# A change to a kernel

A Trainium2 kernel in Tile. Each change is traced through the code before it is run; then its result is given, and at the end why.

## The inputs

From the reference program:

~~~python
D_MODEL = 2048
BATCH = 1
SEQ = 256
DEPTH = 1
CHUNK = 64
Q_BLOCK = 128
ATT_HEADS = 4
ATT_HEAD_DIM = 128
ATT_V_DIM = 2 * ATT_HEAD_DIM
ATT_WIDTH = ATT_HEADS * ATT_V_DIM
ROPE_THETA = 10000.0
CONV_CH = D_MODEL - ATT_WIDTH
CONV_WIDTH = 31
QK_COLS = ATT_HEADS * 2 * ATT_HEAD_DIM
IN_COLS = 2 * QK_COLS + ATT_WIDTH + 2 * CONV_CH
MIX_WIDTH = ATT_WIDTH + CONV_CH
FFN_HIDDEN = int(math.ceil(8 * D_MODEL / 3 / 256) * 256)
EPS = 1e-6
LN_EPS = 1e-5
kernel_name = "hybrid_diffattn_conformerconv_block"
_drawn_inputs = setup_inputs
def setup_inputs(seed: int = 0) -> dict:
    key = jax.random.key(seed)
    ks = jax.random.split(key, 20)
    f32 = jnp.float32
    L = DEPTH
    d = ATT_HEAD_DIM
    nrm = lambda k, shape, s: jax.random.normal(k, shape, f32) * s
    return {
        "x": jax.random.normal(ks[0], (BATCH, SEQ, D_MODEL), f32),
        "norm1_g": 1.0 + nrm(ks[1], (L, D_MODEL), 0.02),
        "w_in": nrm(ks[2], (L, D_MODEL, IN_COLS), D_MODEL ** -0.5),
        "q_norm_g": 1.0 + nrm(ks[3], (L, d), 0.02),
        "k_norm_g": 1.0 + nrm(ks[4], (L, d), 0.02),
        "lambda_q1": nrm(ks[5], (L, d), 0.1),
        "lambda_k1": nrm(ks[6], (L, d), 0.1),
        "lambda_q2": nrm(ks[7], (L, d), 0.1),
        "lambda_k2": nrm(ks[8], (L, d), 0.1),
        "subln_g": 1.0 + nrm(ks[9], (L, ATT_V_DIM), 0.02),
        "conv_w": nrm(ks[10], (L, CONV_WIDTH, 1, CONV_CH), CONV_WIDTH ** -0.5),
        "conv_b": nrm(ks[11], (L, CONV_CH), 0.02),
        "conv_ln_g": 1.0 + nrm(ks[12], (L, CONV_CH), 0.02),
        "conv_ln_b": nrm(ks[13], (L, CONV_CH), 0.02),
        "w_out": nrm(ks[14], (L, MIX_WIDTH, D_MODEL), MIX_WIDTH ** -0.5),
        "norm2_g": 1.0 + nrm(ks[15], (L, D_MODEL), 0.02),
        "w_gate": nrm(ks[16], (L, D_MODEL, FFN_HIDDEN), D_MODEL ** -0.5),
        "w_up": nrm(ks[17], (L, D_MODEL, FFN_HIDDEN), D_MODEL ** -0.5),
        "w_down": nrm(ks[18], (L, FFN_HIDDEN, D_MODEL), FFN_HIDDEN ** -0.5),
    }
def setup_inputs(seed=0):
    import zlib
    import numpy as np
    out = dict(_drawn_inputs(seed))
    spreads = {}
    factors = {'norm1_g': 2.857,
     'q_norm_g': 5.88,
     'k_norm_g': 5.66,
     'lambda_k2': 3.823,
     'subln_g': 5.333,
     'conv_b': 3.369,
     'conv_ln_g': 6.362,
     'conv_ln_b': 7.004,
     'norm2_g': 4.373}
    for name, (base, spread) in spreads.items():
        noise = np.random.default_rng([zlib.crc32(name.encode()), seed]).standard_normal(out[name].shape)
        drawn = base * np.exp(spread * noise) if base else spread * noise
        out[name] = __import__('jax').numpy.asarray(drawn.astype(out[name].dtype))
    for name, factor in factors.items():
        out[name] = (out[name] * factor).astype(out[name].dtype)
    return out
~~~

## The kernel

This version passes the check below.

~~~python
import math
from collections import deque
from contextlib import ExitStack
import numpy as np
import concourse.bass as bass
import concourse.tile as tile
from concourse import mybir
from concourse.masks import make_identity
from concourse._compat import with_exitstack
F32 = mybir.dt.float32
F32R = mybir.dt.float32r
AF = mybir.ActivationFunctionType
ALU = mybir.AluOpType
AX = mybir.AxisListType
P = 128
D = 2048
S = 256
NM = S // P
CHUNK = 64
H = 4
DH = 128
E = 2 * DH
CC = 1024
NCT = CC // P
W = 31
FF = 5632
KD = D // P
N = 512
EPS = 1e-6
LN_EPS = 1e-5
LAMBDA_INIT = 0.8 - 0.6 * math.exp(0.0)
THETA = 10000.0
MASKED = -3.0e38
ROWS = (("norm1_g", "g1", KD), ("norm2_g", "g2", KD), ("subln_g", "sg", 2),
        ("conv_b", "cb", NCT), ("conv_ln_g", "lg", NCT), ("conv_ln_b", "lb", NCT))
VECS = ("q_norm_g", "k_norm_g", "lambda_q1", "lambda_k1", "lambda_q2", "lambda_k2")
NR = sum(n for _, _, n in ROWS)
AT = {key: sum(n for _, _, n in ROWS[:i]) for i, (_, key, _) in enumerate(ROWS)}
NK = 2
WARM = 14
DEBUG = 1
AHEAD = 3
RAW_BUFS = 5
HL_BUFS = 4
KTILE_US = 1.29
TAP_US = 0.396
LO_US = 0.568
FGROUPS = (6, 5)
def rope_constants():
    inv = np.float32(THETA) ** (-np.arange(0, DH, 2, dtype=np.float32) / np.float32(DH))
    ang = np.arange(S, dtype=np.float32)[:, None] * inv[None, :].astype(np.float32)
    c, s = np.cos(ang), np.sin(ang)
    return np.ascontiguousarray(
        np.stack([np.concatenate([c, c], -1), np.concatenate([-s, s], -1)], 1).astype(np.float32)
    )
@with_exitstack
def tile_block(
    ctx: ExitStack,
    tc: tile.TileContext,
    x, w_in, conv_w, w_out, w_gate, w_up, w_down, gains, vecs, rope, out,
):
    nc = tc.nc
    PSUM = bass.MemoryType.PSUM
    act, dve, pool, pe, sp = nc.scalar, nc.vector, nc.gpsimd, nc.tensor, nc.sync
    const = ctx.enter_context(tc.tile_pool(name="const", bufs=1))
    lhs = ctx.enter_context(tc.tile_pool(name="lhs", bufs=KD))
    wp = ctx.enter_context(tc.tile_pool(name="wp", bufs=4))
    small = ctx.enter_context(tc.tile_pool(name="small", bufs=4))
    prestack = ExitStack()
    pre = prestack.enter_context(tc.tile_pool(name="pre", bufs=2))
    acc_ps = ctx.enter_context(tc.tile_pool(name="acc", bufs=4, space=PSUM))
    aux_ps = ctx.enter_context(tc.tile_pool(name="aux", bufs=4, space=PSUM))
    h = [const.tile([P, D], F32, tag=f"h{m}", name=f"h{m}") for m in range(NM)]
    ident = const.tile([P, P], F32, tag="ident", name="ident")
    make_identity(nc, ident)
    neghalf = const.tile([P, 8], F32, tag="neghalf", name="neghalf")
    pool.memset(neghalf, -0.5)
    warm = aux_ps.tile([P, N], F32, tag="aux", name="ps_warm")
    for _ in range(WARM):
        pe.transpose(warm[:, :P], ident, ident)
    rows = const.tile([NR, P], F32, tag="rows", name="rows")
    act.dma_start(out=rows, in_=gains)
    act.copy(small.tile([P, 8], F32, tag="rsq", name="first"), neghalf)
    cols = const.tile([P, NR], F32, tag="cols", name="cols")
    def gain_columns():
        ps = aux_ps.tile([P, N], F32, tag="aux", name="ps_cols")
        pe.transpose(ps[:, :NR], rows, ident[:NR, :NR])
        act.copy(cols, ps[:, :NR])
    def col(key, k):
        return cols[:, AT[key] + k : AT[key] + k + 1]
    cw = const.tile([P, NCT, W], F32, tag="cw", name="cw")
    gcs = {}
    neg_lam = const.tile([P, 1], F32, tag="neg_lam", name="neg_lam")
    cw_rows = [pre.tile([W, N], F32, tag="va", name="cw_rows") for _ in range(CC // N)]
    rt = pre.tile([P, NM, 2, DH], F32, tag="vb", name="rt")
    gb = pre.tile([P, 2, DH], F32, tag="p1", name="gb")
    lamv = pre.tile([P, 4, DH], F32, tag="vc", name="lamv")
    for i in range(CC // N):
        pool.dma_start(out=cw_rows[i], in_=conv_w.rearrange("o w i c -> (o w i) c")[:, i * N : (i + 1) * N])
    for t, v in ((gb, vecs[:2]), (lamv, vecs[2:])):
        pool.dma_start(out=t, in_=v.rearrange("(o v) d -> o v d", o=1).to_broadcast(list(t.shape)))
    pool.dma_start(out=rt, in_=rope.rearrange("(m p) c d -> p m c d", p=P))
    def late_constants():
        pw = aux_ps.tile([P, N], F32, tag="aux", name="ps_cw")
        for ct in range(NCT):
            pe.transpose(pw[:, ct * W : (ct + 1) * W], cw_rows[ct * P // N][:, ct * P % N : ct * P % N + P], ident[:W, :W])
        act.copy(cw.rearrange("p c w -> p (c w)"), pw[:, : NCT * W])
        yield
        pool.tensor_scalar(cols[:, AT["sg"] : AT["sg"] + 2], cols[:, AT["sg"] : AT["sg"] + 2],
                           1.0 - LAMBDA_INIT, 0.0, ALU.mult, ALU.add)
        pool.tensor_scalar(gb[:, 0, :], gb[:, 0, :], 1.0 / math.sqrt(DH), 0.0, ALU.mult, ALU.add)
        hd = DH // 2
        for i, key in enumerate("qk"):
            for m in range(NM):
                t = const.tile([P, 2, DH], F32, tag=f"gcs{key}{m}", name=f"gcs{key}{m}")
                pool.tensor_tensor(t[:, 0, :], rt[:, m, 0, :], gb[:, i, :], ALU.mult)
                pool.tensor_tensor(t[:, 1, :hd], rt[:, m, 1, :hd], gb[:, i, hd:], ALU.mult)
                pool.tensor_tensor(t[:, 1, hd:], rt[:, m, 1, hd:], gb[:, i, :hd], ALU.mult)
                gcs[key, m] = t
        lp = pre.tile([P, 2, DH], F32, tag="att", name="lp")
        for i in range(2):
            pool.tensor_tensor(lp[:, i, :], lamv[:, 2 * i, :], lamv[:, 2 * i + 1, :], ALU.mult)
        for _ in range(4):
            yield
        ls = const.tile([P, 2], F32, tag="ls", name="ls")
        dve.tensor_reduce(ls, lp, AX.X, ALU.add)
        yield
        le = const.tile([P, 2], F32, tag="le", name="le")
        act.activation(le, ls, AF.Exp)
        pool.tensor_tensor(neg_lam, le[:, 1:2], le[:, 0:1], ALU.subtract)
        pool.tensor_scalar(neg_lam, neg_lam, 1.0, -LAMBDA_INIT, ALU.mult, ALU.add)
    def rsqrt_mean(dst, ss, n, eps):
        k = dst.shape[-1]
        t = small.tile([P, 8], F32, tag="rsq", name="rsq")
        pool.tensor_scalar(t[:, :k], ss, 1.0 / n, eps, ALU.mult, ALU.add)
        pool.tensor_tensor(dst, t[:, :k], neghalf[:, :k], ALU.pow)
    def lhs_pair(pfx, k):
        hi = lhs.tile([P, S], F32R, tag="lhi", name=f"{pfx}hi{k}")
        lo = lhs.tile([P, S], F32R, tag="llo", name=f"{pfx}lo{k}")
        return hi, lo
    def split_scaled(pair, src, scale):
        hi, lo = pair
        act.activation(hi, src, AF.Copy, scale=scale)
        dve.scalar_tensor_tensor(lo, src, scale, hi.bitcast(F32), ALU.mult, ALU.subtract)
    running = []
    def start(gen):
        running.append(gen)
    def resume():
        for g in list(running):
            if next(g, StopIteration) is StopIteration:
                running.remove(g)
    side = deque()
    credit = [0.0]
    def spend(us):
        credit[0] -= us
    def run_side():
        credit[0] = min(credit[0] + KTILE_US, KTILE_US)
        while side and credit[0] > 0:
            us, fn = side.popleft()
            spend(us)
            fn()
    chunks = []
    before = {}
    def block(w, c0, ks, xs, done=None, bkey=None, first=True, last=True):
        ks = list(ks)
        bkey = bkey if bkey is not None else ("b", len(chunks))
        for i in range(0, len(ks), NK):
            part = ks[i : i + NK]
            end = i + NK >= len(ks)
            chunks.append(dict(w=w, k0=part[0], nk=len(part), c0=c0, xs=xs, bkey=bkey,
                               first=first and i == 0, last=last and end, done=done if end else None))
    def split_chunk(fine, w, k0, nk, c0, **_):
        raw = wp.tile([P, NK, N], F32, tag="raw", name="raw", bufs=RAW_BUFS)
        parts = [(c0, N)] if isinstance(c0, int) else c0
        o = 0
        for c, n in parts:
            sp.dma_start(out=raw[:, :nk, o : o + n],
                         in_=w[k0 * P : (k0 + nk) * P, c : c + n].rearrange("(k p) n -> p k n", p=P))
            o += n
        hi = wp.tile([P, NK, N], F32R, tag="whi", name="whi", bufs=HL_BUFS)
        lo = wp.tile([P, NK, N], F32R, tag="wlo", name="wlo", bufs=HL_BUFS)
        step = 1 if fine else nk
        for j in range(0, nk, step):
            js = slice(j, j + step)
            act.copy(hi[:, js, :], raw[:, js, :])
            dve.tensor_tensor(lo[:, js, :], raw[:, js, :], hi[:, js, :].bitcast(F32), ALU.subtract)
        spend(LO_US * nk)
        return hi, lo
    def operand(xs, k):
        while (pair := xs(k)) is None:
            if DEBUG: print("late", k, len(side))
            while side:
                side.popleft()[1]()
            resume()
        return pair
    accs = {}
    def multiply(c, hi, lo):
        key = c["bkey"]
        if c["first"]:
            accs[key] = [acc_ps.tile([P, N], F32, tag="acc", name="acc") for _ in range(NM)]
        ps = accs[key]
        nk = c["nk"]
        for j in range(nk):
            xhi, xlo = operand(c["xs"], c["k0"] + j)
            for m in range(NM):
                ms = slice(m * P, (m + 1) * P)
                pe.matmul(ps[m], xhi[:, ms], hi[:, j, :], start=c["first"] and j == 0, stop=False)
                pe.matmul(ps[m], xlo[:, ms], hi[:, j, :], start=False, stop=False)
        resume()
        run_side()
        for m in range(NM):
            ms = slice(m * P, (m + 1) * P)
            for j in range(nk):
                xhi, _ = operand(c["xs"], c["k0"] + j)
                pe.matmul(ps[m], xhi[:, ms], lo[:, j, :], start=False, stop=c["last"] and j == nk - 1)
        resume()
        run_side()
        if c["done"]:
            start(c["done"](ps))
    def run_chunks():
        ready = deque()
        n = len(chunks)
        i = 0
        for t in range(n):
            while i < min(n, t + 1 + lead(t)):
                if i in before:
                    before[i]()
                ready.append(split_chunk(i < 2, **chunks[i]))
                i += 1
            multiply(chunks[t], *ready.popleft())
        while running:
            resume()
    xT = {}
    rstd1 = [const.tile([P, 1], F32, tag=f"rstd1_{m}", name=f"rstd1_{m}") for m in range(NM)]
    ss1 = [small.tile([P, KD // NK], F32, tag=f"ss1_{m}", name=f"ss1_{m}", bufs=1) for m in range(NM)]
    def square_sum(src, accum, **kw):
        junk = pre.tile([P, N], F32, tag="junk", name="junk", bufs=1)
        act.activation(junk[:, : src.shape[-1]], src, AF.Square, accum_out=accum, **kw)
    def x_load(c):
        cs = slice(c * NK * P, (c + 1) * NK * P)
        for m in range(NM):
            sp.dma_start(out=h[m][:, cs], in_=x[m * P : (m + 1) * P, cs])
    def x_chunk(c):
        for k in range(c * NK, (c + 1) * NK):
            ps = aux_ps.tile([P, N], F32, tag="aux", name="ps_x")
            for m in range(NM):
                pe.transpose(ps[:, m * P : (m + 1) * P], h[m][:, k * P : (k + 1) * P], ident)
            xT[k] = lhs_pair("x", k)
            split_scaled(xT[k], ps[:, :S], col("g1", k))
    def x_squares():
        for c in range(KD // NK):
            while len(xT) < (c + 1) * NK:
                yield
            for m in range(NM):
                square_sum(h[m][:, c * NK * P : (c + 1) * NK * P], ss1[m][:, c : c + 1])
            yield
        for m in range(NM):
            ss = small.tile([P, 1], F32, tag="ss1", name="ss1")
            dve.tensor_reduce(ss, ss1[m], AX.X, ALU.add)
            rsqrt_mean(rstd1[m], ss, D, EPS)
    NB = N // P
    HN = N // 2
    upad = [pre.tile([P, NB, S + W - 1], F32, tag=f"upad{b}", name=f"upad{b}", bufs=1) for b in range(CC // N)]
    for b in range(CC // N):
        pool.memset(upad[b][:, :, : W - 1], 0.0)
    y = pre.tile([P, NCT, S], F32, tag="y", name="y", bufs=1)
    def glu_done(b, ps):
        yield
        sig = []
        for m in range(NM):
            sig.append(pre.tile([P, HN], F32, tag="p1", name="sig"))
            act.activation(sig[m], ps[m][:, :HN], AF.Sigmoid, scale=rstd1[m])
        yield
        yield
        us = []
        for m in range(NM):
            u = pre.tile([P, HN], F32, tag="wt", name="u")
            dve.scalar_tensor_tensor(u, ps[m][:, HN:], rstd1[m], sig[m], ALU.mult, ALU.mult)
            us.append(u)
        spend(0.25)
        yield
        yield
        pt = aux_ps.tile([P, 2, S], F32, tag="aux", name="ps_u")
        for j in range(2):
            for m in range(NM):
                pe.transpose(pt[:, j, m * P : (m + 1) * P], us[m][:, j * P : (j + 1) * P], ident)
        c0 = 2 * b
        act.copy(upad[c0 // NB][:, c0 % NB : c0 % NB + 2, W - 1 :], pt)
        yield
        for k in range(W):
            for ct in (c0, c0 + 1):
                side.append((TAP_US, lambda k=k, ct=ct: tap(k, ct)))
        if b % 2:
            side.append((0.0, lambda: start(conv_back(b // 2))))
    def tap(k, ct):
        src = upad[ct // NB][:, ct % NB, k : k + S]
        wk = cw[:, ct, k : k + 1]
        if k == 0:
            dve.tensor_scalar(y[:, ct, :], src, wk, col("cb", ct), ALU.mult, ALU.add)
        else:
            dve.scalar_tensor_tensor(y[:, ct, :], src, wk, y[:, ct, :], ALU.mult, ALU.add)
    ytok = {}
    stats = [small.tile([P, 2, dve.BN_STATS_DIM], F32, tag=f"stats{m}", name=f"stats{m}", bufs=1) for m in range(NM)]
    mixc = {}
    mixa = {}
    def conv_back(b):
        pts = []
        for m in range(NM):
            pt = aux_ps.tile([P, N], F32, tag="aux", name="ps_y")
            for i in range(NB):
                pe.transpose(pt[:, i * P : (i + 1) * P], y[:, b * NB + i, m * P : (m + 1) * P], ident)
            pts.append(pt)
        yield
        for m in range(NM):
            dve.bn_stats(stats[m][:, b, :], pts[m])
            yt = upad[b].rearrange("p c s -> p (c s)")[:, m * N : (m + 1) * N]
            act.copy(yt, pts[m])
            ytok[m, b] = yt
        spend(0.3)
        if b == 0:
            return
        yield
        lnr, lnb = [], []
        for m in range(NM):
            mv = small.tile([P, 2], F32, tag="mv", name="mv")
            dve.bn_aggr(mv, stats[m].rearrange("p a b -> p (a b)"))
            r = small.tile([P, 1], F32, tag="lnr", name="lnr")
            rsqrt_mean(r, mv[:, 1:2], 1.0, LN_EPS)
            nmr = small.tile([P, 1], F32, tag="lnb", name="lnb")
            pool.tensor_tensor(nmr, mv[:, 0:1], r, ALU.mult)
            pool.tensor_scalar(nmr, nmr, -1.0, 0.0, ALU.mult, ALU.add)
            lnr.append(r)
            lnb.append(nmr)
        yield
        yield
        for b in range(2):
            for m in range(NM):
                act.activation(ytok[m, b], ytok[m, b], AF.Identity, bias=lnb[m], scale=lnr[m])
            yield
        for b in range(2):
            for t in range(NB // 2):
                pt = aux_ps.tile([P, 2, S], F32, tag="aux", name="ps_ln")
                for j in range(2):
                    i = 2 * t + j
                    for m in range(NM):
                        pe.transpose(pt[:, j, m * P : (m + 1) * P], ytok[m, b][:, i * P : (i + 1) * P], ident)
                for j in range(2):
                    ct = b * NB + 2 * t + j
                    z = pre.tile([P, S], F32, tag="z", name="z")
                    act.activation(z, pt[:, j, :], AF.Silu, bias=col("lb", ct), scale=col("lg", ct))
                    hi = pre.tile([P, S], F32R, tag="mchi", name=f"mchi{ct}", bufs=NCT)
                    lo = pre.tile([P, S], F32R, tag="mclo", name=f"mclo{ct}", bufs=NCT)
                    act.copy(hi, z)
                    dve.tensor_tensor(lo, z, hi.bitcast(F32), ALU.subtract)
                    mixc[ct] = (hi, lo)
                spend(0.7)
                yield
    v_sb = [pre.tile([P, H * E], F32, tag=f"v{m}", name=f"v{m}", bufs=1) for m in range(NM)]
    qkT = {key: pre.tile([P, 2 * H, S], F32, tag=f"{key}T", name=f"{key}T", bufs=1) for key in "qk"}
    def qk_done(key, b, ps):
        G = N // DH
        yield
        fs = []
        for m in range(NM):
            ss = small.tile([P, G], F32, tag="ssq", name="ssq")
            for j in range(G):
                square_sum(ps[m][:, j * DH : (j + 1) * DH], ss[:, j : j + 1], scale=rstd1[m])
            f = small.tile([P, G], F32, tag="fq", name="fq")
            rsqrt_mean(f, ss, DH, EPS)
            pool.tensor_scalar(f, f, rstd1[m], 0.0, ALU.mult, ALU.add)
            fs.append(f)
            yield
        yield
        for m in range(NM):
            qn = pre.tile([P, G, DH], F32, tag="va", name="qn")
            for j in range(G):
                act.activation(qn[:, j, :], ps[m][:, j * DH : (j + 1) * DH], AF.Copy, scale=fs[m][:, j : j + 1])
            yield
            t1 = pre.tile([P, G, DH], F32, tag="vb", name="t1")
            t2 = pre.tile([P, G, DH], F32, tag="vc", name="t2")
            tab = gcs[key, m]
            hd = DH // 2
            bc = lambda ap, n: ap.unsqueeze(1).to_broadcast([P, G, n])
            dve.tensor_tensor(t1, qn, bc(tab[:, 0, :], DH), ALU.mult)
            dve.tensor_tensor(t2[:, :, :hd], qn[:, :, hd:], bc(tab[:, 1, :hd], hd), ALU.mult)
            dve.tensor_tensor(t2[:, :, hd:], qn[:, :, :hd], bc(tab[:, 1, hd:], hd), ALU.mult)
            dve.tensor_tensor(t1, t1, t2, ALU.add)
            spend(1.65)
            yield
            yield
            pt = aux_ps.tile([P, G, P], F32, tag="aux", name="ps_qk")
            for j in range(G):
                pe.transpose(pt[:, j, :], t1[:, j, :], ident)
            act.copy(qkT[key][:, b * G : (b + 1) * G, m * P : (m + 1) * P], pt)
        if key == "q":
            yield
            for hd in (2 * b, 2 * b + 1):
                start(attend_scores(hd))
                yield
                yield
    wTs = {}
    def attend_scores(hd):
        scs = []
        for m in range(NM):
            L = (m + 1) * P
            sc = aux_ps.tile([P, 2, S], F32, tag="aux", name="ps_s")
            for c in range(2):
                g = 2 * hd + c
                pe.matmul(sc[:, c, :L], qkT["q"][:, g, m * P : (m + 1) * P], qkT["k"][:, g, :L],
                          start=True, stop=True)
            scs.append(sc)
        yield
        prs, sms = [], []
        for m in range(NM):
            L = (m + 1) * P
            sc = scs[m]
            dve.memset(sc[:CHUNK, :, L - CHUNK : L], MASKED)
            nmx = small.tile([P, 2], F32, tag="nmx", name="nmx")
            dve.tensor_reduce(nmx, sc[:, :, :L], AX.X, ALU.max, negate=True)
            pr = pre.tile([P, 2, S], F32, tag="pr", name="pr", bufs=4)
            sm = small.tile([P, 2], F32, tag="sm", name="sm")
            for c in range(2):
                act.activation(pr[:, c, :L], sc[:, c, :L], AF.Exp, bias=nmx[:, c : c + 1],
                               accum_out=sm[:, c : c + 1])
            prs.append(pr)
            sms.append(sm)
        spend(0.1)
        yield
        yield
        rs, a1s = [], []
        for m in range(NM):
            r = small.tile([P, 2], F32, tag="r", name="r")
            dve.reciprocal(r, sms[m])
            a1 = small.tile([P, 1], F32, tag="a1", name="a1")
            pool.tensor_tensor(a1, r[:, 1:2], neg_lam, ALU.mult)
            rs.append(r)
            a1s.append(a1)
        spend(0.3)
        yield
        p1s = []
        for m in range(NM):
            L = (m + 1) * P
            p1 = pre.tile([P, S], F32, tag="p1", name="p1")
            act.activation(p1[:, :L], prs[m][:, 1, :L], AF.Copy, scale=a1s[m])
            p1s.append(p1)
        yield
        wts = []
        for m in range(NM):
            L = (m + 1) * P
            wt = pre.tile([P, S], F32, tag="wt", name="wt")
            dve.scalar_tensor_tensor(wt[:, :L], prs[m][:, 0, :L], rs[m][:, 0:1], p1s[m][:, :L], ALU.mult, ALU.add)
            wts.append(wt)
        spend(0.4)
        yield
        pt = aux_ps.tile([P, 3, P], F32, tag="aux", name="ps_wt")
        pe.transpose(pt[:, 0, :], wts[0][:, :P], ident)
        pe.transpose(pt[:, 1, :], wts[1][:, :P], ident)
        pe.transpose(pt[:, 2, :], wts[1][:, P:], ident)
        wT = qkT["q"][:, 2 * hd : 2 * hd + 2, :].rearrange("p g s -> p (g s)")[:, : 3 * P].rearrange("p (k s) -> p k s", k=3)
        act.copy(wT, pt)
        wTs[hd] = wT
    def v_done(b, ps):
        yield
        for m in range(NM):
            act.activation(v_sb[m][:, b * N : (b + 1) * N], ps[m], AF.Copy, scale=rstd1[m])
        yield
        for hd in (2 * b, 2 * b + 1):
            start(attend_values(hd))
            yield
    def attend_values(hd):
        while hd not in wTs:
            yield
        wT = wTs.pop(hd)
        os_, rs, atts = [], [], []
        for m in range(NM):
            o = aux_ps.tile([P, N], F32, tag="aux", name="ps_o")
            for k in range(m + 1):
                pe.matmul(o[:, :E], wT[:, (0 if m == 0 else 1 + k), :], v_sb[k][:, hd * E : (hd + 1) * E],
                          start=k == 0, stop=k == m)
            os_.append(o)
        yield
        for m in range(NM):
            ss = small.tile([P, 1], F32, tag="sso", name="sso")
            square_sum(os_[m][:, :E], ss)
            r = small.tile([P, 1], F32, tag="ro", name="ro")
            rsqrt_mean(r, ss, E, EPS)
            rs.append(r)
        yield
        yield
        for m in range(NM):
            at_ = pre.tile([P, E], F32, tag="att", name="att")
            act.activation(at_, os_[m][:, :E], AF.Copy, scale=rs[m])
            atts.append(at_)
        yield
        pt = aux_ps.tile([P, 2, S], F32, tag="aux", name="ps_at")
        for e in range(2):
            for m in range(NM):
                pe.transpose(pt[:, e, m * P : (m + 1) * P], atts[m][:, e * P : (e + 1) * P], ident)
        for e in range(2):
            mixa[2 * hd + e] = lhs_pair("a", 2 * hd + e) if hd >= 2 else tuple(
                pre.tile([P, S], F32R, tag=t, name=t, bufs=4) for t in ("mahi", "malo"))
            split_scaled(mixa[2 * hd + e], pt[:, e, :], col("sg", e))
        spend(-0.9)
    hT = {}
    ss2 = [const.tile([P, 4], F32, tag=f"ss2_{m}", name=f"ss2_{m}") for m in range(NM)]
    rstd2 = [const.tile([P, 1], F32, tag=f"rstd2_{m}", name=f"rstd2_{m}") for m in range(NM)]
    def out_done(n, ps):
        cs = slice(n * N, (n + 1) * N)
        for m in range(NM):
            dve.tensor_tensor(h[m][:, cs], h[m][:, cs], ps[m], ALU.add)
        yield
        for t in range(N // P):
            k = n * (N // P) + t
            pt = aux_ps.tile([P, N], F32, tag="aux", name="ps_h")
            for m in range(NM):
                pe.transpose(pt[:, m * P : (m + 1) * P], h[m][:, k * P : (k + 1) * P], ident)
            hT[k] = lhs_pair("h", k)
            split_scaled(hT[k], pt[:, :S], col("g2", k))
            if t % 2:
                yield
        for m in range(NM):
            square_sum(h[m][:, cs], ss2[m][:, n : n + 1])
        if n == D // N - 1:
            yield
            for m in range(NM):
                ss = small.tile([P, 1], F32, tag="ssh", name="ssh")
                dve.tensor_reduce(ss, ss2[m], AX.X, ALU.add)
                rsqrt_mean(rstd2[m], ss, D, EPS)
            yield
            yield
            prestack.close()
            ffn["pool"] = ctx.enter_context(tc.tile_pool(name="ffn", bufs=1))
    ffn = {}
    actT = {}
    sil = {}
    def silu_done(ps):
        yield
        for m in range(NM):
            sil[m] = ffn["pool"].tile([P, N], F32, tag="sil", name="sil", bufs=4)
            act.activation(sil[m], ps[m], AF.Silu, scale=rstd2[m])
    def up_done(j, ps):
        fp = ffn["pool"]
        yield
        aa = []
        for m in range(NM):
            a = fp.tile([P, N], F32, tag="a", name="a", bufs=4)
            dve.scalar_tensor_tensor(a, ps[m], rstd2[m], sil[m], ALU.mult, ALU.mult)
            aa.append(a)
        yield
        for t in range(N // P // 2):
            pt = aux_ps.tile([P, 2, S], F32, tag="aux", name="ps_a")
            for i in range(2):
                for m in range(NM):
                    c = (2 * t + i) * P
                    pe.transpose(pt[:, i, m * P : (m + 1) * P], aa[m][:, c : c + P], ident)
            hi = fp.tile([P, 2, S], F32R, tag="ahi", name="ahi", bufs=FGROUPS[0] * 2)
            lo = fp.tile([P, 2, S], F32R, tag="alo", name="alo", bufs=FGROUPS[0] * 2)
            act.copy(hi, pt)
            dve.tensor_tensor(lo, pt, hi.bitcast(F32), ALU.subtract)
            for i in range(2):
                actT[j * (N // P) + 2 * t + i] = (hi[:, i, :], lo[:, i, :])
            yield
    def down_done(g, n, ps):
        cs = slice(n * N, (n + 1) * N)
        for m in range(NM):
            dve.tensor_tensor(h[m][:, cs], h[m][:, cs], ps[m], ALU.add)
            if g == len(FGROUPS) - 1:
                sp.dma_start(out=out[m * P : (m + 1) * P, cs], in_=h[m][:, cs])
        yield
    QC, KC, VC, AC, GC = 0, 1024, 2048, 3072, 4096
    fx, fh, fa = xT.get, hT.get, actT.get
    fm = lambda k: mixa.get(k) if k < 8 else mixc.get(k - 8)
    for b in range(CC // HN):
        block(w_in, [(GC + b * HN, HN), (AC + b * HN, HN)], range(KD), fx, lambda ps, b=b: glu_done(b, ps))
    for b in range(2):
        block(w_in, KC + b * N, range(KD), fx, lambda ps, b=b: qk_done("k", b, ps))
        block(w_in, QC + b * N, range(KD), fx, lambda ps, b=b: qk_done("q", b, ps))
    for b in range(2):
        block(w_in, VC + b * N, range(KD), fx, lambda ps, b=b: v_done(b, ps))
    for ks, first, last in ((range(0, 4), True, False), (range(4, 8), False, False), (range(8, 16), False, True)):
        for n in range(2):
            block(w_out, n * N, ks, fm, (lambda ps, n=n: out_done(n, ps)) if last else None,
                  bkey=("o", n), first=first, last=last)
    for n in range(2, 4):
        block(w_out, n * N, range(16), fm, lambda ps, n=n: out_done(n, ps))
    j0 = 0
    for g, nb in enumerate(FGROUPS):
        for j in range(j0, j0 + nb):
            block(w_gate, j * N, range(KD), fh, silu_done)
            block(w_up, j * N, range(KD), fh, lambda ps, j=j: up_done(j, ps))
        for n in range(D // N):
            block(w_down, n * N, range(j0 * 4, (j0 + nb) * 4), fa, lambda ps, g=g, n=n: down_done(g, n, ps))
        j0 += nb
    XC = KD // NK
    lead = lambda t: 1 if t < XC else AHEAD
    def x_first(c):
        if c + 1 < XC:
            x_load(c + 1)
        x_chunk(c)
    for c in range(XC):
        before[c] = lambda c=c: x_first(c)
    before[0] = lambda: (x_load(0), gain_columns(), x_first(0))
    before[2] = lambda: (x_first(2), start(x_squares()))
    before[5] = lambda: (x_first(5), start(late_constants()))
    run_chunks()
_FLAT = {"x": (S, D), "w_in": (D, 5120), "conv_w": (1, W, 1, CC), "w_out": (D, D), "w_gate": (D, FF),
         "w_up": (D, FF), "w_down": (FF, D)}
def kernel(**inputs):
    import concourse.bacc as _bacc
    from concourse.bass_utils import run_bass_kernel_spmd as _run
    nc = _bacc.Bacc("TRN2", target_bir_lowering=False, num_devices=1)
    arrays, args = {}, []
    given = {name: np.asarray(inputs[name]).reshape(shape) for name, shape in _FLAT.items()}
    given["gains"] = np.concatenate([np.asarray(inputs[name]).reshape(n, P) for name, _, n in ROWS])
    given["vecs"] = np.concatenate([np.asarray(inputs[name]).reshape(1, DH) for name in VECS])
    given["rope"] = rope_constants()
    for name, a in given.items():
        a = np.ascontiguousarray(a)
        arrays[f"in_{name}_dram"] = a
        args.append(nc.dram_tensor(f"in_{name}_dram", a.shape, mybir.dt.from_np(a.dtype), kind="ExternalInput").ap())
    args.append(nc.dram_tensor("out_0_dram", (S, D), F32, kind="ExternalOutput").ap())
    with tile.TileContext(nc) as tc, tc.manual_schedule():
        tile_block(tc, *args)
    r = _run(nc, [arrays], core_ids=[0])
    return np.asarray(r.results[0]["out_0_dram"]).reshape(1, S, D)
~~~

## The check

Each version is built for the chip and then run in the instruction-level simulator with its race detector on. The run must end, and the outputs must be finite and agree with the reference within bounds. A version can fail by a data race, a semaphore race, a deadlock, NaN or inf, wrong values, a read of memory that it has not written, or a refusal by the build. The simulator fills memory that was never written with NaN and refuses most reads of bytes that still belong to an earlier tile. Tile gives a tile its slot at its first write; tiles of one tag take their slots in the order in which the code first writes them, while other ready work may be reordered; a deadlock over slots is found when the kernel is built.

## Change 1, to the kernel above

~~~diff
--- before.py
+++ after.py
@@ -149,6 +149,9 @@
         for g in list(running):
             if next(g, StopIteration) is StopIteration:
                 running.remove(g)
+    def lag(n):
+        for _ in range(n):
+            yield
     side = deque()
     credit = [0.0]
     def spend(us):
@@ -270,16 +273,14 @@
         for m in range(NM):
             sig.append(pre.tile([P, HN], F32, tag="p1", name="sig"))
             act.activation(sig[m], ps[m][:, :HN], AF.Sigmoid, scale=rstd1[m])
-        yield
-        yield
+        yield from lag(2)
         us = []
         for m in range(NM):
-            u = pre.tile([P, HN], F32, tag="wt", name="u")
+            u = pre.tile([P, HN], F32, tag="wt", name="u", bufs=4)
             dve.scalar_tensor_tensor(u, ps[m][:, HN:], rstd1[m], sig[m], ALU.mult, ALU.mult)
             us.append(u)
         spend(0.25)
-        yield
-        yield
+        yield from lag(3)
         pt = aux_ps.tile([P, 2, S], F32, tag="aux", name="ps_u")
         for j in range(2):
             for m in range(NM):
@@ -287,7 +288,10 @@
         c0 = 2 * b
         act.copy(upad[c0 // NB][:, c0 % NB : c0 % NB + 2, W - 1 :], pt)
         yield
-        for k in range(W):
+        for ct in (c0, c0 + 1):
+            act.activation(y[:, ct, :], upad[ct // NB][:, ct % NB, :S], AF.Identity,
+                           bias=col("cb", ct), scale=cw[:, ct, :1])
+        for k in range(1, W):
             for ct in (c0, c0 + 1):
                 side.append((TAP_US, lambda k=k, ct=ct: tap(k, ct)))
         if b % 2:
@@ -295,10 +299,7 @@
     def tap(k, ct):
         src = upad[ct // NB][:, ct % NB, k : k + S]
         wk = cw[:, ct, k : k + 1]
-        if k == 0:
-            dve.tensor_scalar(y[:, ct, :], src, wk, col("cb", ct), ALU.mult, ALU.add)
-        else:
-            dve.scalar_tensor_tensor(y[:, ct, :], src, wk, y[:, ct, :], ALU.mult, ALU.add)
+        dve.scalar_tensor_tensor(y[:, ct, :], src, wk, y[:, ct, :], ALU.mult, ALU.add)
     ytok = {}
     stats = [small.tile([P, 2, dve.BN_STATS_DIM], F32, tag=f"stats{m}", name=f"stats{m}", bufs=1) for m in range(NM)]
     mixc = {}
@@ -369,13 +370,12 @@
             rsqrt_mean(f, ss, DH, EPS)
             pool.tensor_scalar(f, f, rstd1[m], 0.0, ALU.mult, ALU.add)
             fs.append(f)
-            yield
-        yield
+            yield from lag(2)
         for m in range(NM):
             qn = pre.tile([P, G, DH], F32, tag="va", name="qn")
             for j in range(G):
                 act.activation(qn[:, j, :], ps[m][:, j * DH : (j + 1) * DH], AF.Copy, scale=fs[m][:, j : j + 1])
-            yield
+            yield from lag(2)
             t1 = pre.tile([P, G, DH], F32, tag="vb", name="t1")
             t2 = pre.tile([P, G, DH], F32, tag="vc", name="t2")
             tab = gcs[key, m]
@@ -386,8 +386,7 @@
             dve.tensor_tensor(t2[:, :, hd:], qn[:, :, :hd], bc(tab[:, 1, hd:], hd), ALU.mult)
             dve.tensor_tensor(t1, t1, t2, ALU.add)
             spend(1.65)
-            yield
-            yield
+            yield from lag(4)
             pt = aux_ps.tile([P, G, P], F32, tag="aux", name="ps_qk")
             for j in range(G):
                 pe.transpose(pt[:, j, :], t1[:, j, :], ident)
@@ -409,24 +408,27 @@
                 pe.matmul(sc[:, c, :L], qkT["q"][:, g, m * P : (m + 1) * P], qkT["k"][:, g, :L],
                           start=True, stop=True)
             scs.append(sc)
-        yield
-        prs, sms = [], []
+        yield from lag(2)
+        nmxs, prs, sms = [], [], []
         for m in range(NM):
             L = (m + 1) * P
             sc = scs[m]
             dve.memset(sc[:CHUNK, :, L - CHUNK : L], MASKED)
             nmx = small.tile([P, 2], F32, tag="nmx", name="nmx")
             dve.tensor_reduce(nmx, sc[:, :, :L], AX.X, ALU.max, negate=True)
+            nmxs.append(nmx)
+        spend(0.1)
+        yield from lag(3)
+        for m in range(NM):
+            L = (m + 1) * P
             pr = pre.tile([P, 2, S], F32, tag="pr", name="pr", bufs=4)
             sm = small.tile([P, 2], F32, tag="sm", name="sm")
             for c in range(2):
-                act.activation(pr[:, c, :L], sc[:, c, :L], AF.Exp, bias=nmx[:, c : c + 1],
+                act.activation(pr[:, c, :L], scs[m][:, c, :L], AF.Exp, bias=nmxs[m][:, c : c + 1],
                                accum_out=sm[:, c : c + 1])
             prs.append(pr)
             sms.append(sm)
-        spend(0.1)
-        yield
-        yield
+        yield from lag(2)
         rs, a1s = [], []
         for m in range(NM):
             r = small.tile([P, 2], F32, tag="r", name="r")
@@ -436,22 +438,22 @@
             rs.append(r)
             a1s.append(a1)
         spend(0.3)
-        yield
+        yield from lag(2)
         p1s = []
         for m in range(NM):
             L = (m + 1) * P
             p1 = pre.tile([P, S], F32, tag="p1", name="p1")
             act.activation(p1[:, :L], prs[m][:, 1, :L], AF.Copy, scale=a1s[m])
             p1s.append(p1)
-        yield
+        yield from lag(2)
         wts = []
         for m in range(NM):
             L = (m + 1) * P
-            wt = pre.tile([P, S], F32, tag="wt", name="wt")
+            wt = pre.tile([P, S], F32, tag="wt", name="wt", bufs=4)
             dve.scalar_tensor_tensor(wt[:, :L], prs[m][:, 0, :L], rs[m][:, 0:1], p1s[m][:, :L], ALU.mult, ALU.add)
             wts.append(wt)
         spend(0.4)
-        yield
+        yield from lag(4)
         pt = aux_ps.tile([P, 3, P], F32, tag="aux", name="ps_wt")
         pe.transpose(pt[:, 0, :], wts[0][:, :P], ident)
         pe.transpose(pt[:, 1, :], wts[1][:, :P], ident)
~~~

### Trace

1. The diff, hunk by hunk.
 - `lag(n)` is added, a generator of n bare yields.
 - `glu_done`: the waits become 2 and 3. Tile `u` on tag `wt` gets `bufs=4`.
 - `glu_done`/`tap`: tap 0 moves from DVE to `act.activation(y[:, ct, :], ..., AF.Identity, bias=col("cb", ct), scale=cw[:, ct, :1])`. The side list runs k = 1..30.
 - `qk_done`: waits become 2 per m after the squares, 2 after `qn`, 4 after `t1`. They touch acc tiles and tags va, vb, vc, ssq, fq.
 - `attend_scores`: max and exp are separated by `lag(3)`. Waits are now 2, 3, 2, 2, 2, 4. They touch aux banks and tags nmx, sm, pr, r, a1, p1, wt.

2. Does `yield from lag(n)` work in `resume`? `next(g, StopIteration)` returns None at each inner yield, and the lag's end is absorbed by `yield from`. Exactly n resumes pass. Closed.

3. Is there space for two more `wt` slots of 1024 B? Bytes per partition:
 - const: h 16384, ident 512, neghalf 32, rows 512, cols 256, cw 992, gcs 4096, eight small tiles and neg_lam 288 = 23072 with padding.
 - lhs: 32768. wp: 5·4096 + 8·4096 = 53248. small: 14 tags·4·32 + 64 + 128 = 1984.
 - pre: va, vb, vc 12288; p1, att, junk 6144; upad 9152; y 8192; wt 4096; z 2048; mchi/mclo 16384; v 8192; qkT 16384; pr 8192; mahi/malo 8192 = 99264.
 - It fits with about 2,500 B over. Both users of `wt` say `bufs=4`, so the tag is consistent.

4. Is `cw` written before the new ACT tap 0? `before[5]` starts `late_constants` at t = 4, and its first resume writes `cw`. `glu_done(0)` starts after chunk 7 and reaches the activation at its 8th resume. `cb` comes from `gain_columns` in `before[0]`. Bias and scale are [P, 1] fp32 SBUF operands, which ScalarE takes. The pad is zeroed by `pool.memset`. The activation is emitted before `side.append` of taps 1..30, so `y` is seeded first, and Tile orders ACT to DVE. The value is w0·u + cb, as before. Closed.

5. Do the acc banks (4 slots, 2 per block) free in time? A w_in block is KD/NK = 8 chunks with two resumes each, so 16 resumes. Let T count resumes after the block ends. In `qk_done`: T=1 first yield; T=2 squares m0; T=4 squares m1; T=6 `qn` m0; T=8 `t1`; T=12 transpose m0 and `qn` m1, the last read of `ps`; T=14 `t1` m1; T=18 transpose m1. The block after next first writes its acc after T=16, and 12 is below that. Closed. `glu_done` reads acc at T=2 and T=4, also fine.

6. When do the score generators run now? For a q block: after T=18 comes one yield, T=19 `start(attend_scores(2*b))`, two yields, T=21 the second start. `resume` walks `list(running)`, so a started generator first runs on the next resume: `sc` of the first head at T=20, of the second at T=22. Inside: `sc` at r, max at r+2, exp at r+5. The first head holds its two aux banks over T=20..25, the second over T=22..27. Formerly exp came at r+1, and the first head ran at T=13 and 14.

7. Who else wants aux in those windows, with `aux_ps` at `bufs=4`? After Q0 (chunks 40-47), T=22..25 lies in chunks 58-60, and `qk_done("k",1)` first transposes at T=16+12=28. The first pair of heads holds exactly four. `conv_back(0)` follows 120 side entries at about 3.6 per chunk from chunk 11, near chunk 47, so it does not obviously meet them. This pair closes.

8. The pair after Q1 (chunks 56-63): V0 is the very next block, chunks 64-71, resumes T=1..16. `v_done(0)` then starts: T=17 first yield, T=18 evacuation into `v_sb`, T=19 `start(attend_values(0))`, T=20 `start(attend_values(1))`. Are `wTs[0]` and `wTs[1]` ready? A score generator ends at r+15: on the Q0 count T=35 and T=37, which are T=3 and T=5 on the Q1 count (32 resumes later). Both are ready, so `while hd not in wTs` does not wait.

9. Aux slots by resume on the Q1 count:
 - T=20: `attend_scores(2)` was started by `qk_done`, which stands before `v_done` in `running`, so it writes two `ps_s`. Then `attend_values(0)` writes two `ps_o`. Four of four are held.
 - T=21: `attend_values(0)` emits its ACT squares; `attend_values(1)` emits `pe.matmul(o[:, :E], ...)` into a fifth aux tile.
 - Which release can serve it? `ps_o` of head 0 is last read by `act.activation(at_, os_[m][:, :E], ...)`, at T=23. `ps_s` of head 2 is last read by the Exp at T=25. Neither has been emitted yet.

10. Could the fifth matmul simply wait? At T=22, `attend_values(1)` emits `square_sum(os_[m][:, :E], ss)` on ACT, reading that fifth tile. The `at_` activation that would free a bank is emitted at T=23, behind this square on ACT. The Trainium skill states that ScalarE's queue is strict FIFO. So the PE matmul waits for ACT's `at_`, `at_` stands behind ACT's square, and the square waits for the PE matmul. The cycle is closed. In addition, the chunk matmuls on PE sit behind the blocked matmul.

11. Is this overlap new? With the old waits, `qk_done` started its heads at T=12 and T=14, so `ps_s` lived over T=13..14 and T=15..16. The `ps_o` pairs at T=20 and T=21 then had four free banks, and the transposes at T=24 came after the T=23 release. The old demand peaked at four there, the new one reaches six. Could a reordering builder hoist `at_`? The kernel is built under `tc.manual_schedule()`, whose name points to code order; only free reordering of ACT would avoid the cycle.

12. Remaining tags, briefly. `pr` has 4 slots: head 2 spans T=25..31, head 3 T=27..33, four tiles, enough. `wt` with 4: T=31..35 and 33..37, four tiles, enough. `p1` with 2: T=29..31, then from T=31, where the older head is resumed first, so its reads precede. `nmx`, `sm`, `r`, `a1` hold at most four. None fails.

13. Weighing: arithmetic, operands, space and acc banks close. The one fault is the demand for aux PSUM banks at T=21 after Q1, where the lengthened `attend_scores` meets `attend_values`. It follows from fixed resume counts and not from timing, and it would be met while the kernel is built. The forecast is a slot deadlock; the doubt left is only whether the builder reorders ACT.

Verdict before the run: it deadlocks (chance of passing: 12 in 100).

### Result

The version deadlocked.

~~~text
DeadlockException: Deadlock detected!
Tile ps_o_2393 (needed by I-2394, InstMatmult from kernel.py::480) is waiting for a slot of tag 'aux' of pool 'aux' (bufs=4); all of that tag's slots are held by ps_o_2357, ps_o_2359, ps_s_2351, ps_s_2354.
Tile raw_2624 (needed by I-2625, InstDMACopy from kernel.py::180) is waiting for a slot of tag 'raw' (without tag= or offset=, a tile's tag is its name) of pool 'wp' (bufs=5); all of that tag's slots are held by raw_2431, raw_2481, raw_2526, raw_2563, raw_2595.
If the tiles on a line above must be live at the same time, raise bufs= for their tag or give some of them another tag.
  line 624, in kernel: with tile.TileContext(nc) as tc, tc.manual_schedule():
~~~

## Trying a fix

Steps 9 and 10 found this fault: `ps_o_2393` is head 1's fifth `aux` tile; head 0's `ps_o_2357`, `ps_o_2359` and head 2's `ps_s_2351`, `ps_s_2354` hold `bufs=4`. `raw_2624` is the DMA queue behind it. Values must await the later heads' Exp; the lags stay.

~~~diff
--- before.py
+++ after.py
@@ -399,4 +399,5 @@
                 yield
     wTs = {}
+    scored = set()
     def attend_scores(hd):
         scs = []
@@ -429,4 +430,5 @@
             prs.append(pr)
             sms.append(sm)
+        scored.add(hd)
         yield from lag(2)
         rs, a1s = [], []
@@ -471,5 +473,5 @@
             yield
     def attend_values(hd):
-        while hd not in wTs:
+        while hd not in wTs or min(hd + 2, H - 1) not in scored:
             yield
         wT = wTs.pop(hd)
~~~

Head 0's values move to T=25 and head 1's to T=27, each behind the Exp that frees two banks, so the demand stays at four. `mixa` is ready at T=29 and T=31, before `w_out` reads it after T=32 and T=34. Heads 2 and 3 keep T=36 and T=37. The risk left is `conv_back(1)` meeting a full `aux`; its taps should last to about chunk 87, well beyond. Chance of passing: 85 in 100.

The patched version passed the check.

The run confirms that the slot deadlock is gone; it tested all three hunks together, and not on a chip. The patch cures the fault. It moves head 0's values from T=20 to T=25, where they still overlap head 3's `ps_s` tiles, and head 1's from T=21 to T=28. The forecast of T=27 for head 1 is wrong: `attend_values(1)` stands before `attend_scores(3)` in `running`, so it sees that head in `scored` one resume later. Its `mixa` is ready at T=32, not T=31, which is still before the read after T=34. "head 1's fifth `aux` tile" is wrong: it is head 1's first, the fifth wanted. "must await" is too strong: by the slot rule, the later heads' scores could wait for the values instead. `conv_back` takes two banks without such a guard.

## Why change 1 failed

The deciding rule stands in the message: a tag with all its slots held cannot serve another first write, so the reads that free a slot must not be queued behind anything that waits on that write. Before the change the Exp came one resume after the score matmuls. `qk_done` had also started its heads at resumes 12 and 14, so both later heads had given back their `ps_s` banks by resume 16, before `attend_values(0)` asked for any at 20.

On a chip. The build stops while the instructions are being ordered, so no program exists and nothing reaches a chip.

The trace in hindsight. The forecast was right, and steps 9 and 10 decided it. Recounted, the resumes of steps 5, 6, 8 and 9 hold, and so do the space total of 210336 bytes and the margin of about 2,500. Step 11's "the new one reaches six" is right for resume 21 but is not the peak: head 3 would ask for two more `ps_s` at 22, before any release, which makes eight. Step 11's old peak of four holds for tiles kept from one resume to the next, but its "four free banks" leaves out a tile: with the old waits head 3 wrote its `ps_wt` tile at 21, between the two `ps_o` pairs. That tile was harmless, because its only reader, `act.copy(wT, pt)`, was issued before the second pair. Step 11 inferred code order only from the name `manual_schedule()`; the result settles that no reordering avoided the deadlock. Step 7's timing of `conv_back(0)` was an estimate; the message lists no `ps_y`, and the patched version passed without touching `conv_back`.

To carry over. When waits are lengthened in interleaved generators that share one tag, tabulate by resume which tiles each generator holds, from first write to last read. Compare the sum with `bufs`, including where different kinds of generator now overlap. Where the sum is larger, check whether a read that frees a slot is queued behind something that waits for one.
